# Start-up rework of the hybrid layer kernel: x loading and transposition, first input-projection block order, load hooks and PE warm-up

A Trainium2 kernel in Tile, reviewed for correctness before it was run.

## The reference

~~~python
import math
import jax, jax.numpy as jnp
from jax import lax
import numpy as np
D_MODEL = 2048
BATCH = 1
SEQ = 256
DEPTH = 1
MIX_WIDTH = D_MODEL
SSM_WIDTH = MIX_WIDTH // 2
SSM_GROUP = 16
SSM_GROUPS = SSM_WIDTH // SSM_GROUP
SSM_STATE = 64
SGU_WIDTH = MIX_WIDTH - SSM_WIDTH
SGU_HEADS = 8
SGU_HEAD_DIM = SGU_WIDTH // SGU_HEADS
SGU_CHUNK = 128
IN_WIDTH = SSM_WIDTH + 2 * SGU_WIDTH
D_FF = 4 * D_MODEL
EPS = 1e-6
DT_MIN = 1e-3
DT_MAX = 1e-1
kernel_name = "hymba_style_s5_sgu_hybrid_layer"
def rmsnorm(x, g):
    xf = x.astype(jnp.float32)
    xf = xf * lax.rsqrt(jnp.mean(xf * xf, axis=-1, keepdims=True) + EPS)
    return (xf * g.astype(jnp.float32)).astype(x.dtype)
def layernorm(x, g, b):
    xf = x.astype(jnp.float32)
    mu = jnp.mean(xf, axis=-1, keepdims=True)
    var = jnp.mean(jnp.square(xf - mu), axis=-1, keepdims=True)
    y = (xf - mu) * lax.rsqrt(var + EPS) * g.astype(jnp.float32) + b.astype(jnp.float32)
    return y.astype(x.dtype)
def _scan_combine(left, right):
    a_l, b_l = left
    a_r, b_r = right
    return a_l * a_r, a_r * b_l + b_r
def s5_mixer(u, a_re, a_im, b_re, b_im, c_re, c_im, d, log_dt, glu_w, glu_b):
    dtype = u.dtype
    bsz, seq, _ = u.shape
    uf = u.astype(jnp.float32).reshape(bsz, seq, SSM_GROUPS, SSM_GROUP)
    lam = lax.complex(a_re.astype(jnp.float32), a_im.astype(jnp.float32))
    dt = jnp.exp(log_dt.astype(jnp.float32))[:, None]
    a_bar = jnp.exp(lam * dt)
    b_mat = lax.complex(b_re.astype(jnp.float32), b_im.astype(jnp.float32))
    b_bar = ((a_bar - 1.0) / lam)[..., None] * b_mat
    bu = jnp.einsum('bsgh,gph->bsgp', uf.astype(jnp.complex64), b_bar)
    a_seq = jnp.broadcast_to(a_bar, bu.shape)
    _, states = lax.associative_scan(_scan_combine, (a_seq, bu), axis=1)
    c_mat = lax.complex(c_re.astype(jnp.float32), c_im.astype(jnp.float32))
    y = jnp.einsum('bsgp,ghp->bsgh', states, c_mat).real + d.astype(jnp.float32) * uf
    y = jax.nn.gelu(y.reshape(bsz, seq, SSM_WIDTH))
    gate = jax.nn.sigmoid(y @ glu_w.astype(jnp.float32) + glu_b.astype(jnp.float32))
    return (y * gate).astype(dtype)
def sgu_mixer(z, ln_g, ln_b, w_s, b_s):
    bsz, seq, _ = z.shape
    u, v = jnp.split(jax.nn.gelu(z), 2, axis=-1)
    v = layernorm(v, ln_g, ln_b)
    v = v.reshape(bsz, seq // SGU_CHUNK, SGU_CHUNK, SGU_HEADS, SGU_HEAD_DIM)
    causal = jnp.tril(jnp.ones((SGU_CHUNK, SGU_CHUNK), dtype=bool))
    w = jnp.where(causal[None], w_s, jnp.zeros_like(w_s))
    mixed = jnp.einsum('hts,bcshd->bcthd', w, v) + b_s.T[:, :, None]
    return u * mixed.reshape(bsz, seq, SGU_WIDTH)
def setup_inputs(seed: int = 0) -> dict:
    key = jax.random.key(seed)
    ks = jax.random.split(key, 24)
    L = DEPTH
    G, P, H = SSM_GROUPS, SSM_STATE, SSM_GROUP
    f32 = jnp.float32
    nrm = lambda k, shape: jax.random.normal(k, shape, f32)
    x = nrm(ks[0], (BATCH, SEQ, D_MODEL))
    norm_mix_g = 1.0 + 0.02 * nrm(ks[1], (L, D_MODEL))
    w_in = nrm(ks[2], (L, D_MODEL, IN_WIDTH)) * D_MODEL ** -0.5
    n = jnp.arange(P, dtype=f32)
    ssm_a_re = -0.5 + 0.01 * nrm(ks[3], (L, G, P))
    ssm_a_im = math.pi * n + 0.01 * nrm(ks[4], (L, G, P))
    ssm_b_re = nrm(ks[5], (L, G, P, H)) * (2.0 * H) ** -0.5
    ssm_b_im = nrm(ks[6], (L, G, P, H)) * (2.0 * H) ** -0.5
    ssm_c_re = nrm(ks[7], (L, G, H, P)) * (2.0 * P) ** -0.5
    ssm_c_im = nrm(ks[8], (L, G, H, P)) * (2.0 * P) ** -0.5
    ssm_d = nrm(ks[9], (L, G, H))
    ssm_log_dt = jax.random.uniform(ks[10], (L, G), f32, math.log(DT_MIN), math.log(DT_MAX))
    ssm_glu_w = nrm(ks[11], (L, SSM_WIDTH, SSM_WIDTH)) * SSM_WIDTH ** -0.5
    ssm_glu_b = 0.01 * nrm(ks[12], (L, SSM_WIDTH))
    sgu_ln_g = 1.0 + 0.02 * nrm(ks[13], (L, SGU_WIDTH))
    sgu_ln_b = 0.01 * nrm(ks[14], (L, SGU_WIDTH))
    sgu_w = nrm(ks[15], (L, SGU_HEADS, SGU_CHUNK, SGU_CHUNK)) * 0.5 * SGU_CHUNK ** -0.5
    sgu_b = 1.0 + 0.01 * nrm(ks[16], (L, SGU_HEADS, SGU_CHUNK))
    out_norm_ssm_g = 1.0 + 0.02 * nrm(ks[17], (L, SSM_WIDTH))
    out_norm_sgu_g = 1.0 + 0.02 * nrm(ks[18], (L, SGU_WIDTH))
    w_out = nrm(ks[19], (L, MIX_WIDTH, D_MODEL)) * MIX_WIDTH ** -0.5
    norm_mlp_g = 1.0 + 0.02 * nrm(ks[20], (L, D_MODEL))
    w_up = nrm(ks[21], (L, D_MODEL, D_FF)) * D_MODEL ** -0.5
    w_down = nrm(ks[22], (L, D_FF, D_MODEL)) * D_FF ** -0.5
    norm_final_g = 1.0 + 0.02 * nrm(ks[23], (D_MODEL,))
    return {"x": x, "norm_mix_g": norm_mix_g, "w_in": w_in,
            "ssm_a_re": ssm_a_re, "ssm_a_im": ssm_a_im,
            "ssm_b_re": ssm_b_re, "ssm_b_im": ssm_b_im,
            "ssm_c_re": ssm_c_re, "ssm_c_im": ssm_c_im,
            "ssm_d": ssm_d, "ssm_log_dt": ssm_log_dt,
            "ssm_glu_w": ssm_glu_w, "ssm_glu_b": ssm_glu_b,
            "sgu_ln_g": sgu_ln_g, "sgu_ln_b": sgu_ln_b,
            "sgu_w": sgu_w, "sgu_b": sgu_b,
            "out_norm_ssm_g": out_norm_ssm_g, "out_norm_sgu_g": out_norm_sgu_g,
            "w_out": w_out, "norm_mlp_g": norm_mlp_g,
            "w_up": w_up, "w_down": w_down, "norm_final_g": norm_final_g}
def reference(x, norm_mix_g, w_in, ssm_a_re, ssm_a_im, ssm_b_re, ssm_b_im,
              ssm_c_re, ssm_c_im, ssm_d, ssm_log_dt, ssm_glu_w, ssm_glu_b,
              sgu_ln_g, sgu_ln_b, sgu_w, sgu_b, out_norm_ssm_g, out_norm_sgu_g,
              w_out, norm_mlp_g, w_up, w_down, norm_final_g):
    for l in range(DEPTH):
        h = rmsnorm(x, norm_mix_g[l])
        z = h @ w_in[l]
        z_ssm = z[..., :SSM_WIDTH]
        z_sgu = z[..., SSM_WIDTH:]
        y_ssm = s5_mixer(z_ssm, ssm_a_re[l], ssm_a_im[l], ssm_b_re[l], ssm_b_im[l],
                         ssm_c_re[l], ssm_c_im[l], ssm_d[l], ssm_log_dt[l],
                         ssm_glu_w[l], ssm_glu_b[l])
        y_sgu = sgu_mixer(z_sgu, sgu_ln_g[l], sgu_ln_b[l], sgu_w[l], sgu_b[l])
        mixed = jnp.concatenate([rmsnorm(y_ssm, out_norm_ssm_g[l]),
                                 rmsnorm(y_sgu, out_norm_sgu_g[l])], axis=-1)
        x = x + mixed @ w_out[l]
        h = rmsnorm(x, norm_mlp_g[l])
        x = x + jnp.square(jax.nn.relu(h @ w_up[l])) @ w_down[l]
    return rmsnorm(x, norm_final_g)
_first_inputs = setup_inputs
def setup_inputs(seed=0):
    import zlib
    import numpy as np
    out = dict(_first_inputs(seed))
    spreads = {}
    factors = {'norm_mix_g': 3.306,
     'ssm_a_re': 200.0,
     'ssm_glu_b': 26.255,
     'sgu_ln_g': 200.0,
     'sgu_ln_b': 200.0,
     'sgu_b': 200.0,
     'out_norm_ssm_g': 73.544,
     'out_norm_sgu_g': 74.47,
     'norm_mlp_g': 14.008,
     'norm_final_g': 23.884,
     'ssm_a_im': 16.409,
     'ssm_b_re': 29.752,
     'ssm_b_im': 29.144,
     'ssm_c_re': 29.352,
     'ssm_c_im': 29.611,
     'ssm_log_dt': 17.353}
    for name, (base, spread) in spreads.items():
        noise = np.random.default_rng([zlib.crc32(name.encode()), seed]).standard_normal(out[name].shape)
        drawn = base * np.exp(spread * noise) if base else spread * noise
        out[name] = __import__('jax').numpy.asarray(drawn.astype(out[name].dtype))
    for name, factor in factors.items():
        out[name] = (out[name] * factor).astype(out[name].dtype)
    return out
_narrow_inputs = setup_inputs
def setup_inputs(seed=0):
    out = dict(_narrow_inputs(seed))
    wider = {'sgu_ln_g': 11.5,
     'sgu_ln_b': 12.0,
     'sgu_b': 8.83,
     'out_norm_ssm_g': 4.01,
     'out_norm_sgu_g': 4.0,
     'norm_final_g': 3.25}
    for name, times in wider.items():
        mean = out[name].mean()
        out[name] = (mean + times * (out[name] - mean)).astype(out[name].dtype)
    return out
_drawn_inputs = setup_inputs
def setup_inputs(seed=0):
    import zlib
    import numpy as np
    out = dict(_drawn_inputs(seed))
    spreads = {}
    factors = {}
    for name, (base, spread) in spreads.items():
        noise = np.random.default_rng([zlib.crc32(name.encode()), seed]).standard_normal(out[name].shape)
        drawn = base * np.exp(spread * noise) if base else spread * noise
        out[name] = __import__('jax').numpy.asarray(drawn.astype(out[name].dtype))
    for name, factor in factors.items():
        out[name] = (out[name] * factor).astype(out[name].dtype)
    return out
~~~

## The kernel before

This version passed the check below.

Parts that the change does not touch are left out, as marked.

~~~python
import math
from contextlib import ExitStack, nullcontext
import concourse.bass as bass
import concourse.tile as tile
from concourse import mybir
from concourse.masks import make_identity
from concourse._compat import with_exitstack
F32 = mybir.dt.float32
F32R = mybir.dt.float32r
I32 = mybir.dt.int32
BF16 = mybir.dt.bfloat16
AF = mybir.ActivationFunctionType
ALU = mybir.AluOpType
AX = mybir.AxisListType
PSUM = bass.MemoryType.PSUM
P = 128
D = 2048
S = 256
DFF = 8192
W1024 = 1024
NPAIR = 32
ROUNDS = 4
RP = NPAIR // ROUNDS
T4 = 4
NC4 = S // T4
EPS = 1e-6
MAGIC = 12582912.0
TWO_PI = 2.0 * math.pi
Z_PACE, PACE = 1.8, 4
WARMUPS = 8
def _split3(v):
    import struct
    def top(x, bits):
        m, e = math.frexp(x)
        return math.ldexp(math.floor(m * (1 << bits)) / (1 << bits), e)
    def f32(x):
        return struct.unpack("f", struct.pack("f", x))[0]
    a = top(v, 11)
    b = top(v - a, 11)
    return a, b, f32(v - a - b)
@with_exitstack
def hybrid_layer_kernel(
    ctx: ExitStack,
    tc: tile.TileContext,
    x, norm_mix_g, w_in, a_re, a_im, b_re, b_im, c_re, c_im, ssm_d, log_dt, glu_w, glu_b,
    ln_g, ln_b, sgu_w, sgu_b, ong_ssm, ong_sgu, w_out, norm_mlp_g, w_up, w_down, norm_final_g,
    out,
):
    nc = tc.nc
    V, A, T, G = nc.vector, nc.scalar, nc.tensor, nc.gpsimd
# ... lines 51 to 54 left out
    const = ctx.enter_context(tc.tile_pool(name="const", bufs=1))
    apool = ctx.enter_context(tc.tile_pool(name="apool", bufs=1))
    blkp = ctx.enter_context(tc.tile_pool(name="blkp", bufs=4))
    dpool = ctx.enter_context(tc.tile_pool(name="dpool", bufs=1, space=bass.MemoryType.DRAM))
    psa = ctx.enter_context(tc.tile_pool(name="psa", bufs=4, space=PSUM))
    wp1 = ctx.enter_context(tc.tile_pool(name="wp1", bufs=3))
    tmpool = ctx.enter_context(tc.tile_pool(name="tmpool", bufs=2))
    front = ExitStack()
    psx = front.enter_context(tc.tile_pool(name="psx", bufs=1, space=PSUM))
    pss_ = front.enter_context(tc.tile_pool(name="pss", bufs=3, space=PSUM))
    sp = front.enter_context(tc.tile_pool(name="ssmp", bufs=1))
    uid = [0]
    def nm(s):
        uid[0] += 1
        return f"{s}_{uid[0]}"
    def blk(shape, dt=F32, name="blk"):
        return blkp.tile(shape, dt, tag="blk", name=nm(name))
    acc_pools = [psa]
    def acc(shape, name="acc"):
        acc_pools.append(acc_pools.pop(0))
        return acc_pools[-1].tile(shape, F32, tag="acc", name=nm(name))
    def aux(shape, name="aux"):
        return psx.tile(shape, F32, tag="aux", name=nm(name))
    def sx(shape, name="sx"):
        return pss_.tile(shape, F32, tag="sx", name=nm(name))
    def sq2k(shape, tag, bufs, name=None):
        return sp.tile(shape, F32, tag=tag, bufs=bufs, name=nm(name or tag))
    def tmpm(shape, dt=F32, name="tmpm"):
        return tmpool.tile(shape, dt, tag="tmpm", name=nm(name))
    def tmp(shape, name="tmp"):
        return sq2k(shape, "tmp", 4, name)
    def split(hi, lo, src):
        A.activation(hi, src, AF.Copy)
        V.tensor_sub(lo, src, hi.bitcast(F32))
    bg = []
    debt = [-8.0]
    def pump(d):
        debt[0] += d
        while bg and debt[0] > 0:
            try:
                with tc.high_priority(offset=0):
                    c = next(bg[0])
                debt[0] -= c[0] + 0.4 * c[1] + 1 * c[2]
            except StopIteration:
                bg.pop(0)
    def drain_bg():
        while bg:
            pump(1e9)
    fences = []
    def fence(ins):
        fences[:] = [ins.ins] * 4
    def behind():
        return tc.issue_after(fences.pop()) if fences else nullcontext()
    KS = 2
    stream = {"pool": wp1, "fine": True, "kd": 2, "raw": 4, "d": 0.0}
    hooks = []
    def wparts(w, k0, nk, c0, places=None):
        wp, kd = stream["pool"], stream["kd"]
        for q in range(0, nk, kd):
            raw = wp.tile([P, kd, 512], F32, tag="raw", bufs=stream["raw"], name=nm("raw"))
            r0_ = (k0 + q) * P
            fine = stream.pop("fine", False)
            step = 1 if fine else kd
            for s in range(0, kd, step):
                nc.sync.dma_start(
                    raw[:, s : s + step],
                    w[r0_ + s * P : r0_ + (s + step) * P, c0 : c0 + 512].rearrange("(k p) c -> p k c", p=P),
                )
                if fine and s == 0:
                    hooks.pop(0)()
            if hooks:
                hooks.pop(0)()
            for s in range(0, kd, KS):
                if places:
                    hi, lo = places[(q + s) // KS]
                else:
                    hi = wp.tile([P, KS, 512], F32R, tag="whi", bufs=3, name=nm("whi"))
                    lo = wp.tile([P, KS, 512], F32R, tag="wlo", bufs=3, name=nm("wlo"))
                if fine:
                    for kk in range(KS):
                        split(hi[:, kk], lo[:, kk], raw[:, s + kk])
                else:
                    split(hi, lo, raw[:, s : s + KS])
                yield q + s, hi, lo
    def block_A(w, k0, nk, c0, act):
        banks = [acc([P, 2, S], "accA") for _ in range(2)]
        for kp0, hi, lo in wparts(w, k0, nk, c0):
            for m in range(4):
                o = banks[m // 2][:, m % 2]
                ms = slice(m * P, m * P + P)
                for kk in range(KS):
                    kp = kp0 + kk
                    xh, xl = act(kp)
                    first = kp == 0 and m % 2 == 0
                    with behind():
                        T.matmul(o, hi[:, kk, ms], xh, start=first, stop=False, skip_group_check=True)
                    T.matmul(o, hi[:, kk, ms], xl, start=False, stop=False, skip_group_check=True)
                    T.matmul(o, lo[:, kk, ms], xh, start=False, stop=(kp == nk - 1), skip_group_check=True)
                pump(stream["d"] / 4)
        return banks
    def block_A2(w, k0, nk, c0, act):
        banks = [acc([P, 2, S], "accA") for _ in range(4)]
        for kp0, hi, lo in wparts(w, k0, nk, c0):
            for m in range(4):
                o = banks[m]
                ms = slice(m * P, m * P + P)
                for kk in range(KS):
                    kp = kp0 + kk
                    xhl = act(kp)
                    T.matmul(o, hi[:, kk, ms], xhl, start=(kp == 0), stop=False, skip_group_check=True)
                    T.matmul(
                        o[:, 1], lo[:, kk, ms], xhl[:, 0], start=False, stop=(kp == nk - 1),
                        skip_group_check=True,
                    )
        return banks
    def block_B(w, k0, nk, c0, act):
        banks = [acc([P, 512], "accB") for _ in range(2)]
        for kp0, hi, lo in wparts(w, k0, nk, c0):
            for t in range(2):
                ts_ = slice(t * P, t * P + P)
                for kk in range(KS):
                    kp = kp0 + kk
                    xh, xl = act(kp)
                    with behind():
                        T.matmul(banks[t], xh[:, ts_], hi[:, kk], start=(kp == 0), stop=False)
                    T.matmul(banks[t], xh[:, ts_], lo[:, kk], start=False, stop=False)
                    T.matmul(banks[t], xl[:, ts_], hi[:, kk], start=False, stop=(kp == nk - 1))
                    pump(stream["d"] / 4)
        return banks
    xin = [blk([P, D], name="xin") for _ in range(2)]
    gnat = const.tile([16, P], F32, name="gnat")
    vnat = blk([40, P], name="vnat")
    anat = tmp([64, P], "anat")
    ldt_all = tmp([P, 64], "ldt_all")
    dnat = tmp([32, 4, 32], "dnat")
    def load_x(c, n=512):
        cs_ = slice(c, c + n)
        for t in range(2):
            nc.sync.dma_start(xin[t][:, cs_], x[t * P : (t + 1) * P, cs_])
    def load_small():
        nc.sync.dma_start(anat[0:32, :], a_re[0].rearrange("(q g) p -> q (g p)", g=2))
        nc.sync.dma_start(anat[32:64, :], a_im[0].rearrange("(q g) p -> q (g p)", g=2))
        nc.sync.dma_start(ldt_all, log_dt[0].partition_broadcast(P))
    def load_vecs():
        r0 = 0
        for v in (norm_mlp_g, ong_ssm, ong_sgu, glu_b):
            n = v.shape[1] // P
            nc.sync.dma_start(vnat[r0 : r0 + n, :], v[0].rearrange("(k p) -> k p", p=P))
            r0 += n
    nc.sync.dma_start(gnat, norm_mix_g[0].rearrange("(k p) -> k p", p=P))
    load_x(0, 256)
    ident = const.tile([P, P], F32, name="ident")
    make_identity(nc, ident)
    onesm = const.tile([P, P], F32, name="onesm")
    V.memset(onesm, 1.0)
    ones = onesm[:, 0:1]
    halfpi = const.tile([P, 1], F32, name="halfpi")
    V.memset(halfpi, math.pi / 2)
    eps_c = const.tile([P, 1], F32, name="eps_c")
    V.memset(eps_c, EPS)
    warm = const.tile([P, 1], F32, name="warm")
    A.activation(warm, eps_c, AF.Sin)
    vecs = const.tile([P, 56], F32, name="vecs")
    g_mix, g_mlp = vecs[:, 0:16], vecs[:, 16:32]
    g_ssm, g_sgu, gb = vecs[:, 32:40], vecs[:, 40:48], vecs[:, 48:56]
    def rstd_newton(dst, ss, scale, n):
        m = const.tile([P, n], F32, name=nm("rn_m"))
        t1 = const.tile([P, n], F32, name=nm("rn_t"))
        V.tensor_scalar(m, ss, scale, EPS, ALU.mult, ALU.add)
        V.tensor_scalar(dst.bitcast(I32), m.bitcast(I32), 1, None, ALU.logical_shift_right)
        V.tensor_scalar(dst.bitcast(I32), dst.bitcast(I32), -1, 0x5F3759DF, ALU.mult, ALU.add)
        for _ in range(3):
            V.tensor_tensor(t1, dst, dst, ALU.mult)
            V.scalar_tensor_tensor(t1, t1, -0.5, m, ALU.mult, ALU.mult)
            V.scalar_tensor_tensor(dst, t1, 1.5, dst, ALU.add, ALU.mult)
    def rstd_sqrt(dst, ss, scale, n):
        m = const.tile([P, n], F32, name=nm("rq_m"))
        t1 = const.tile([P, n], F32, name=nm("rq_t"))
        A.activation(dst, ss, AF.Sqrt, scale=scale, bias=eps_c)
        V.tensor_scalar(m, ss, scale, EPS, ALU.mult, ALU.add)
        V.reciprocal(dst, dst)
        V.tensor_tensor(t1, dst, dst, ALU.mult)
        V.scalar_tensor_tensor(t1, t1, -0.5, m, ALU.mult, ALU.mult)
        V.scalar_tensor_tensor(dst, t1, 1.5, dst, ALU.add, ALU.mult)
    pwarm = sx([P, P], "pwarm")
    for i in range(WARMUPS):
        T.matmul(pwarm, onesm, onesm, start=True, stop=True)
    def prep_vecs(dst, nat, n):
        pv = aux([P, n], "pv")
        T.transpose(pv, nat, ident[:n, :n])
        V.tensor_copy(dst, pv)
    xT = apool.tile([P, 16, 2, S], F32R, tag="xT", name="xT")
    ssx = const.tile([P, 2, 4], F32, name="ssx")
    rsx = const.tile([P, 2], F32, name="rsx")
    rsB = const.tile([P, S], F32, name="rsB")
    def prep_x(i):
        pt = acc([P, 2, S], "ptx")
        for kk in range(2):
            k = 2 * i + kk
            for t in range(2):
                T.transpose(pt[:, kk, t * P : (t + 1) * P], xin[t][:, k * P : (k + 1) * P], ident)
        for kk in range(2):
            k = 2 * i + kk
            xins[i] = A.activation(xT[:, k, 0], pt[:, kk], AF.Copy, scale=g_mix[:, k : k + 1])
            V.scalar_tensor_tensor(
                xT[:, k, 1], pt[:, kk], g_mix[:, k : k + 1], xT[:, k, 0].bitcast(F32),
                ALU.mult, ALU.subtract,
            )
    xins = {}
    def x_stats(j):
        with tc.issue_after(xins[2 * j + 1].ins):
            for t in range(2):
                junk = tmpm([P, 512], BF16, "junk")
                A.activation(
                    junk, xin[t][:, j * 512 : (j + 1) * 512], AF.Square, accum_out=ssx[:, t, j : j + 1]
                )
    def x_rstd():
        ssx1 = const.tile([P, 2], F32, name="ssx1")
        V.tensor_reduce(ssx1, ssx, AX.X, ALU.add)
        rstd_newton(rsx, ssx1, 1.0 / D, 2)
        prs_ = aux([P, S], "prs")
        for t in range(2):
            dg = tmpm([P, P], F32, "dg")
            V.tensor_scalar(dg, ident, rsx[:, t : t + 1], None, ALU.mult)
            T.matmul(prs_[:, t * P : (t + 1) * P], onesm, dg, start=True, stop=True)
        V.tensor_copy(rsB, prs_)
    def hook(*fs):
        hooks.append(lambda: [f(*a_) for f, *a_ in fs])
    prep_vecs(vecs[:, 0:16], gnat, 16)
    prep_x(0)
    hook((load_x, 256, 256))
    hook((load_x, 512), (prep_x, 1))
    hook((load_x, 1024), (prep_x, 2), (prep_x, 3))
    hook((load_x, 1536), (x_stats, 0))
    hook((load_small,), (prep_x, 4), (prep_x, 5))
    hook((x_stats, 1))
    hook((prep_x, 6), (prep_x, 7), (x_stats, 2))
    hook((x_stats, 3), (x_rstd,))
    hook((load_vecs,))
    for _ in range(3):
        hook()
    hook((prep_vecs, vecs[:, 16:56], vnat, 40))
    def act_xT(k):
        return xT[:, k, 0], xT[:, k, 1]
    Bt = sp.tile([P, 2, NPAIR, 16], F32, name="Bt")
    Ct = sp.tile([P, 2, NPAIR, 16], F32, name="Ct")
    Qb = sp.tile([P, 2, RP, 4, 2, 16], F32, name="Qb")
    Gp = sp.tile([P, RP, 2, 4, 16], F32, name="Gp")
    Tp = sp.tile([P, RP, 2, 4, 16], F32, name="Tp")
    Eg = sp.tile([P, RP, 2, NC4], F32, name="Eg")
    for z in (Qb, Tp, Eg):
        V.memset(z, 0.0)
    id16 = const.tile([32, 16], F32, name="id16")
    V.tensor_tensor(id16, ident[0:32, 0:16], ident[0:32, 16:32], ALU.add)
    gmask = const.tile([32, 2], F32, name="gmask")
    V.tensor_reduce(
        gmask, ident[0:32, 0:32].rearrange("p (g h) -> p g h", g=2), AX.X, ALU.add
    )
    cidx_i = sp.tile([P, NC4], I32, name="cidx_i")
    G.iota(cidx_i, pattern=[[1, NC4]], base=0, channel_multiplier=0)
    cidx = sp.tile([P, NC4], F32, name="cidx")
    G.tensor_copy(cidx, cidx_i)
    def t32(name):
        return sp.tile([P, 32], F32, name=nm(name))
    def s32(tag):
        return sp.tile([P, 32], F32, tag=tag, bufs=2, name=nm(tag))
    lam = sp.tile([P, 2, 32], F32, name="lam")
    lre, lim = lam[:, 0], lam[:, 1]
    dcol, frq, rho4 = t32("dcol"), t32("frq"), t32("rho4")
    chr_ = sp.tile([P, 4, 2, 32], F32, name="chr_")
    chi_ = sp.tile([P, 4, 2, 32], F32, name="chi_")
    def exact_exp(dst, src):
        xc, k, r, k1 = s32("xc"), s32("k"), s32("r"), s32("k1")
        V.tensor_scalar(xc, src, -104.0, 89.5, ALU.max, ALU.min)
        V.tensor_scalar(k, xc, 1.0 / math.log(2.0), MAGIC, ALU.mult, ALU.add)
        V.tensor_scalar(k, k, -MAGIC, None, ALU.add)
        V.scalar_tensor_tensor(r, k, -0.693359375, xc, ALU.mult, ALU.add)
        V.scalar_tensor_tensor(r, k, 2.12194440e-4, r, ALU.mult, ALU.add)
        V.tensor_scalar(dst, r, 1.0 / math.factorial(7), None, ALU.mult)
        for n in range(6, 0, -1):
            V.scalar_tensor_tensor(dst, dst, 1.0 / math.factorial(n), r, ALU.add, ALU.mult)
        V.tensor_scalar(dst, dst, 1.0, None, ALU.add)
        V.tensor_scalar(k1, k, 0.5, MAGIC, ALU.mult, ALU.add)
        V.tensor_scalar(k1, k1, -MAGIC, None, ALU.add)
        V.tensor_sub(k, k, k1)
        for kk in (k1, k):
            ki = sp.tile([P, 32], I32, tag="ki", bufs=2, name=nm("ki"))
            V.tensor_scalar(ki, kk, 127.0, None, ALU.add)
            V.tensor_scalar(ki, ki, 23, None, ALU.logical_shift_left)
            V.tensor_tensor(dst, dst, ki.bitcast(F32), ALU.mult)
    def reduce_mod(dst, src, m):
        c1, c2, c3 = _split3(m)
        n = s32("n")
        V.tensor_scalar(n, src, 1.0 / m, MAGIC, ALU.mult, ALU.add)
        V.tensor_scalar(n, n, -MAGIC, None, ALU.add)
        V.scalar_tensor_tensor(dst, n, -c1, src, ALU.mult, ALU.add)
        V.scalar_tensor_tensor(dst, n, -c2, dst, ALU.mult, ALU.add)
        V.scalar_tensor_tensor(dst, n, -c3, dst, ALU.mult, ALU.add)
    def gen_scalars():
        pa = sx([P, 64], "pa")
        T.transpose(pa, anat, ident[:64, :64])
        V.tensor_copy(lam.rearrange("p a q -> p (a q)"), pa)
        ldt = s32("ldt")
# ... lines 358 to 373 left out
        reduce_mod(r4, th, math.pi / 2)
        V.tensor_scalar(frq, r4, 2.0 / math.pi, None, ALU.mult)
        V.tensor_tensor(rho4, er, er, ALU.mult)
        V.tensor_tensor(rho4, rho4, rho4, ALU.mult)
# ... lines 378 to 381 left out
        nr, den, tq = t32("nr"), t32("den"), t32("tq")
        V.tensor_scalar(nr, ar, -1.0, None, ALU.add)
        V.tensor_tensor(den, lre, lre, ALU.mult)
        V.tensor_tensor(tq, lim, lim, ALU.mult)
# ... lines 386 to 399 left out
        ta = sp.tile([P, 2, 32], F32, name="ta")
# ... lines 401 to 408 left out
    def gen_ct():
        bcn = sp.tile([P, D], F32, tag="W1", bufs=1, name="bcn")
        for i, src in enumerate((b_re, b_im, c_re, c_im)):
            rows_ = bcn[i * 32 : (i + 1) * 32]
            if i < 2:
                nc.sync.dma_start(rows_, src[0].rearrange("(q g) p h -> q (g p h)", g=2))
            else:
                for g in range(2):
                    nc.sync.dma_start(
                        rows_.rearrange("q (c g p) -> q g c p", c=16, g=2)[:, g],
                        src[0].rearrange("(q g) c p -> q g c p", g=2)[:, g],
                    )
        for e in range(4):
            nc.sync.dma_start(dnat[:, e, :], ssm_d[0].rearrange("(q g) c -> q (g c)", g=2))
        yield 0.0, 0.0, 0.0
        bn = bcn[0:64].rearrange("r (gp h) -> r h gp", h=16)
        cn = bcn[64:128].rearrange("r (c gp) -> r c gp", c=16)
        for which in range(2):
            rs_ = slice(which * 64, (which + 1) * 64)
            for h2 in range(2):
                pc = sx([P, 8, 2, 32], "pc")
                for h8 in range(8):
                    T.transpose(
                        pc[:, h8].rearrange("p i q -> p (i q)"),
                        (bn if which == 0 else cn)[:, h2 * 8 + h8], ident[rs_, rs_],
                    )
                dst = (Bt if which == 0 else Ct)[:, :, :, h2 * 8 : (h2 + 1) * 8]
                if which == 0:
                    A.activation(
                        dst.rearrange("p i q h -> p (i q) h"), pc.rearrange("p h i q -> p (i q) h"), AF.Copy
                    )
                    yield 0.0, 0.7, 0.6
                else:
                    for i in range(2):
                        A.activation(
                            dst[:, i], pc[:, :, i].rearrange("p h q -> p q h"), AF.Copy,
                            scale=(1.0 if i == 0 else -1.0),
                        )
                    yield 0.0, 0.9, 0.6
        pd = sx([P, 32], "pd")
        T.transpose(pd, dnat.rearrange("q e c -> q (e c)"), ident[:32, :32])
        A.activation(dcol, pd, AF.Copy)
        yield 0.0, 0.1, 0.0
# ... lines 452 to 464 left out
    qcs, gcs = {}, {}
    def bc_s(ch, which, r):
        prs = slice(r * RP, (r + 1) * RP)
        return ch[:, :, which, prs].rearrange("p n q -> p q n").unsqueeze(3).to_broadcast(sh4)
    def bc_m(m, i, r):
        return m[:, i, r * RP : (r + 1) * RP].unsqueeze(2).to_broadcast(sh4)
    def gen_qprod(r):
        qcs[r] = [sq2k(sh4, "qc", 2) for _ in range(2)]
        yield from cmul(qcs[r], bc_s(chr_, 0, r), bc_s(chi_, 0, r), bc_m(Bt, 0, r), bc_m(Bt, 1, r),
                        sh4, ALU.subtract, ALU.add)
    def gen_qcopy(r):
        for i in range(2):
            for g in range(2):
                ps_ = slice(g * 64, (g + 1) * 64)
                A.activation(Qb[ps_, i, :, :, g, :], qcs[r][i][ps_], AF.Copy)
                yield 0.0, 0.5, 0.0
    def gen_w1(r):
        W1 = sp.tile([P, 2, RP, P], F32, tag="W1", bufs=1, name=nm("W1"))
        w1s[r] = W1
        for i in range(2):
            for h2 in range(2):
                pw = sx([P, 4, P], "pw")
                for k in range(4):
                    T.transpose(
                        pw[:, k], Qb[:, i, h2 * 4 + k].rearrange("p e g h -> p (e g h)"), ident
                    )
                    if k == 1:
# ... lines 492 to 494 left out
    def gen_tab(r):
        prs = slice(r * RP, (r + 1) * RP)
        cosT, sinT, rhoT = (sp.tile(sh, F32, tag=n_, bufs=(1 if n_ == "rhoT" else 2), name=nm(n_)) for n_ in ("cosT", "sinT", "rhoT"))
        tabs[r] = (cosT, sinT, rhoT)
# ... lines 499 to 528 left out
    def gen_k(r):
        prs = slice(r * RP, (r + 1) * RP)
        pk = sx([32, RP, 4, 16], "pk")
        for q in range(RP):
            for i in range(2):
                last = T.matmul(
                    pk[:, q].rearrange("p d c -> p (d c)"), Qb[:, i, q, 0].rearrange("p g h -> p (g h)"),
                    gcs[r][i][:, q, 0:4].rearrange("p d c -> p (d c)"),
                    start=(i == 0), stop=(i == 1),
                )
        fence(last)
        yield 0.0, 0.0, 1.6
        k4 = sq2k([32, RP, 4, 16], "k4", 1)
# ... lines 542 to 556 left out
    zd = dpool.tile([W1024, 4, NC4], F32, name="zd")
    yd = dpool.tile([W1024, 4, NC4], F32, name="yd")
    u2, yTs = {}, {}
    def z_out(r, bank):
# ... lines 561 to 565 left out
        rows_ = zd[r * 256 : (r + 1) * 256]
        nc.sync.dma_start(rows_.rearrange("(m p) j c -> p m j c", p=P), zst)
        u2[r] = sq2k([P, RP, NC4], "uy", 5, "u2")
        for e in range(4):
            nc.sync.dma_start(
                u2[r][e * 32 : (e + 1) * 32], rows_[:, 3 - e, :].rearrange("(q p) c -> p q c", p=32)
            )
    e63 = slice(0, NC4 - 1)
    pfs = {}
    def gen_f(r):
        pfs[r] = [sx(sh, "pf") for _ in range(2)]
        for q in range(RP):
            for i in range(2):
                T.matmul(pfs[r][i][:, q], w1s[r][:, i, q], u2[r][:, q], start=True, stop=True)
            yield 0.0, 0.0, 0.45
    def gen_rot(r):
# ... lines 582 to 590 left out
        for i in range(2):
# ... lines 592 to 596 left out
            for g in range(2):
                gs_ = slice(g * 64, (g + 1) * 64)
                V.tensor_tensor(
                    Eg[i * 64 : (i + 1) * 64, :, g, 1:], t1[gs_], t2[gs_],
                    ALU.subtract if i == 0 else ALU.add,
                )
                yield 0.6, 0.0, 0.0
    def gen_y(r):
        py = sx(sh, "py")
        for q in range(RP):
            T.matmul(
                py[:, q], Tp[:, q].rearrange("p g j c -> p (g j c)"), u2[r][:, q],
                start=(q == 0), stop=False, skip_group_check=True,
            )
            if q % 2 == 1:
                yield 0.0, 0.0, 0.45
        for g in range(2):
            for q in range(RP):
                last = T.matmul(
                    py[g * 64 : (g + 1) * 64, q], Gp[:, q, g].rearrange("p j c -> p (j c)"), Eg[:, q, g],
                    start=False, stop=True, skip_group_check=True,
                )
        fence(last)
        yield 0.0, 0.0, 1.6
        yst = sq2k(sh, "zst", 2, "yst")
        A.activation(yst, py, AF.Gelu_apprx_tanh)
        rows_ = yd[r * 256 : (r + 1) * 256]
        for g in range(2):
            for j in range(4):
                p0 = g * 64 + j * 16
                nc.sync.dma_start(
                    rows_[:, j, :].rearrange("(q g p) c -> g p q c", g=2, p=16)[g], yst[p0 : p0 + 16]
                )
        yTs[r] = sq2k([P, 2, 4, NC4], "uy", 5, "yT")
        nc.sync.dma_start(yTs[r], rows_.rearrange("(m p) j c -> p m j c", p=P))
        yield 0.0, 0.5, 0.0
    def zip_gens(*gens):
        gens = list(gens)
        while gens:
            for g_ in list(gens):
                try:
                    yield next(g_)
                except StopIteration:
                    gens.remove(g_)
    bg += [gen_scalars(), gen_ct(), gen_qprod(0), gen_qcopy(0), gen_w1(0), gen_tab(0), gen_gprod(0),
           gen_gcopy(0), gen_k(0), gen_qprod(1), gen_qcopy(1), gen_tab(1), gen_gprod(1)]
    stream["d"] = Z_PACE
    for n in range(2):
        banks = block_A(w_in, 0, 16, n * 512, act_xT)
        for i, bank in enumerate(banks):
            z_out(n * 2 + i, bank)
    def gen_lane(r):
        if r > 0:
            yield from gen_gcopy(r)
            yield from gen_k(r)
            if r < 3:
                yield from gen_qcopy(r + 1)
                yield from gen_gprod(r + 1)
                yield from gen_tab(r + 1)
        if r < 3:
            yield from gen_w1(r + 1)
        if r < 2:
            yield from gen_qprod(r + 2)
    def gen_rest():
        for r in range(4):
            yield from gen_f(r)
            yield from zip_gens(gen_rot(r), gen_lane(r))
            yield from gen_y(r)
    bg.append(gen_rest())
    stream["d"] = PACE
    lngw = blk([P, 2, W1024], name="lngw")
    nc.sync.dma_start(lngw[:, 0], ln_g[0].partition_broadcast(P))
    wbuf = blk([P, 2, 8, P], name="wbuf")
    wraw = wbuf[:, 0]
    nc.sync.dma_start(wraw, sgu_w.rearrange("h t s -> t h s"))
    G.affine_select(
        out=wraw, in_=wraw, pattern=[[0, 8], [-1, P]], compare_op=ALU.is_ge, fill=0.0,
# ... lines 674 to 679 left out
    bhi, blo = wbuf[0:8, 1, 3:6].bitcast(F32R), brow.bitcast(F32R)
    nc.sync.dma_start(brow[:, 0], ln_b.rearrange("o (h t) -> (o h) t", h=8))
    nc.sync.dma_start(brow[:, 2], sgu_b)
    vn = blk([P, 2, W1024], name="vn")
    for n in range(2):
        banks = block_B(w_in, 0, 16, 2048 + n * 512, act_xT)
        for t in range(2):
            A.activation(
                vn[:, t, n * 512 : (n + 1) * 512], banks[t], AF.Gelu_apprx_tanh, scale=rsx[:, t : t + 1]
            )
        if n == 0:
            for h2 in range(2):
                pw = aux([P, 4, P], "pwt")
                for h in range(4):
                    T.transpose(pw[:, h], wraw[:, h2 * 4 + h], ident)
                A.activation(wT[:, h2 * 4 : (h2 + 1) * 4], pw, AF.Copy)
            rw = const.tile([P, 8], F32, name="rw")
            rw8 = const.tile([P, 8, 8], F32, name="rw8")
            V.tensor_reduce(rw8, wraw.rearrange("p h (a b) -> p h a b", b=16), AX.X, ALU.add)
            V.tensor_reduce(rw, rw8, AX.X, ALU.add)
            pr = aux([8, P], "pr")
            T.transpose(pr, rw, ident)
            A.activation(brow[:, 1], pr, AF.Copy)
            split(bhi, blo, brow)
            halves = ((bhi, bhi, blo, None, None), (bhi, blo, bhi, bhi, blo))
            for side in range(2):
                for i, half in enumerate(halves[side]):
                    if half is not None:
                        which = 0 if side == 0 else (1 if i < 3 else 2)
                        nc.gpsimd.dma_start(
                            rows[i : i + 1, side].rearrange("o (h t) -> o h t", h=8), half[:, which]
                        )
    def gen_ln():
        for t in range(2):
            st = const.tile([P, 2, 6], F32, name=nm("bnst"))
            for n in range(2):
                V.bn_stats(st[:, n], vn[:, t, n * 512 : (n + 1) * 512])
            mv = const.tile([P, 2], F32, name=nm("bnmv"))
            V.bn_aggr(mv, st)
            rv = const.tile([P, 1], F32, name=nm("bnrs"))
# ... lines 720 to 727 left out
    for n in range(2):
        banks = block_A(w_in, 0, 16, 1024 + n * 512, act_xT)
        for i in range(2):
            m0 = n * 4 + i * 2
            um = uT[:, m0 : m0 + 2]
            V.tensor_tensor(um, banks[i], rsB.unsqueeze(1).to_broadcast([P, 2, S]), ALU.mult)
            A.activation(um, um, AF.Gelu_apprx_tanh)
    hl = apool.tile([P, 2, 8, 2, S], F32R, tag="xT", name="hl")
    yhl, bhl = hl[:, 0], hl[:, 1]
    def rms_stats(sq_of, dst, nm_):
        tot = tmpool.tile([P, 2, S], F32, tag="sqt", bufs=1, name=nm("sqt"))
# ... lines 739 to 745 left out
        for t in range(2):
            T.matmul(pss[:, t : t + 1], tot[:, 0, t * P : (t + 1) * P], ones, start=True, stop=True)
        V.tensor_copy(dst, pss)
    for h2 in range(4):
        pm = acc([P, 2, S], "pm")
        for hh in range(2):
            h = h2 * 2 + hh
            hs = slice(h * P, (h + 1) * P)
            T.matmul(
                pm[:, hh].rearrange("p (c t) -> p c t", c=2), rows[:, 0, hs],
                rows[:, 1, hs].unsqueeze(1).to_broadcast([5, 2, P]),
                start=True, stop=False, skip_group_check=True,
            )
            for c in range(2):
                T.matmul(
                    pm[:, hh, c * P : (c + 1) * P], vn[:, c, hs], wT[:, h],
                    start=False, stop=True, skip_group_check=True,
                )
        V.tensor_tensor(uT[:, h2 * 2 : h2 * 2 + 2], pm, uT[:, h2 * 2 : h2 * 2 + 2], ALU.mult)
# ... lines 765 to 771 left out
    ssb = const.tile([P, 2], F32, name="ssb")
    rsb = const.tile([P, 2], F32, name="rsb")
    rms_stats(lambda h2, sq: A.activation(sq, uT[:, h2 * 2 : h2 * 2 + 2], AF.Square), ssb, "b")
    rstd_newton(rsb, ssb, 1.0 / W1024, 2)
    x2 = []
    for t in range(2):
        xt = blk([P, D], name="x2")
        nc.sync.dma_start(xt, x[t * P : (t + 1) * P, :])
        x2.append(xt)
    def wout_half(kt0, act, rs):
        for n in range(4):
            banks = block_B(w_out, kt0, 8, n * 512, act)
            for t in range(2):
                sl = x2[t][:, n * 512 : (n + 1) * 512]
                V.scalar_tensor_tensor(sl, banks[t], rs[:, t : t + 1], sl, ALU.mult, ALU.add)
            yield n
    for _ in wout_half(8, lambda k: (bhl[:, k, 0], bhl[:, k, 1]), rsb):
        pass
    drain_bg()
    stream["d"] = 0.0
    for r in range(4):
        A.activation(yhl[:, 2 * r : 2 * r + 2, 0], yTs[r].rearrange("p m j c -> p m (j c)"), AF.Copy)
# ... lines 794 to 799 left out
    for n in range(2):
        banks = block_A(glu_w, 0, 8, n * 512, lambda k: (yhl[:, k, 0], yhl[:, k, 1]))
        for i in range(2):
            gt = tmpm([P, 2, 4, NC4], F32, "gt")
            for mm in range(2):
                m = n * 4 + i * 2 + mm
                A.activation(
                    gt[:, mm].rearrange("p j c -> p (j c)"), banks[i][:, mm], AF.Sigmoid,
                    bias=gb[:, m : m + 1],
                )
# ... lines 810 to 821 left out
    ssa = const.tile([P, 2], F32, name="ssa")
    rsa = const.tile([P, 2], F32, name="rsa")
# ... lines 824 to 829 left out
    ss2 = const.tile([P, 2, 4], F32, name="ss2")
    x2T = apool.tile([P, 16, 2, S], F32R, tag="xT", name="x2T")
    for n in wout_half(0, lambda k: (ahl[k // 4][:, k % 4, 0], ahl[k // 4][:, k % 4, 1]), rsa):
        for t in range(2):
            junk = tmpm([P, 512], F32, "junk2")
            A.activation(junk, x2[t][:, n * 512 : (n + 1) * 512], AF.Square, accum_out=ss2[:, t, n : n + 1])
        for k2 in range(2):
            pt = sx([P, 2, S], "ptx2")
            for kk in range(2):
                k = n * 4 + k2 * 2 + kk
                for t in range(2):
                    T.transpose(pt[:, kk, t * P : (t + 1) * P], x2[t][:, k * P : (k + 1) * P], ident)
            for kk in range(2):
                k = n * 4 + k2 * 2 + kk
# ... lines 844 to 848 left out
    ss2s = const.tile([P, 2], F32, name="ss2s")
    V.tensor_reduce(ss2s, ss2, AX.X, ALU.add)
    rs2 = const.tile([P, 2], F32, name="rs2")
    rstd_newton(rs2, ss2s, 1.0 / D, 2)
    rs2q = const.tile([P, 2], F32, name="rs2q")
    V.tensor_tensor(rs2q, rs2, rs2, ALU.mult)
    front.close()
    psm = ctx.enter_context(tc.tile_pool(name="psm", bufs=4, space=PSUM))
    acc_pools[:] = [psa] * 4 + [psm] * 4
    mp = ctx.enter_context(tc.tile_pool(name="mlp", bufs=1))
    gfin = mp.tile([P, D], F32, name="gfin")
    nc.sync.dma_start(gfin, norm_final_g.partition_broadcast(P))
    dacc = mp.tile([P, 2, D], F32, name="dacc")
    ss3 = const.tile([P, 2, 8], F32, name="ss3")
    V.memset(ss3, 0.0)
    def last_add(t, c, cw, bank):
        d_ = dacc[:, t, c : c + cw]
        V.scalar_tensor_tensor(d_, bank, rs2q[:, t : t + 1], d_, ALU.mult, ALU.add)
        junk = mp.tile([P, 512], F32, tag="rl", bufs=2, name=nm("junk3"))
# ... lines 868 to 871 left out
    NF = 4
    for f in range(NF):
        hT = []
        for cb in range(4):
            banks = block_A2(w_up, 0, 16, f * 2048 + cb * 512, lambda k: x2T[:, k])
            ht = mp.tile([P, 4, 2, S], F32R, tag="hT", bufs=6, name=nm("hT"))
            for i in range(2):
                rl = mp.tile([P, 2, S], F32, tag="rl", bufs=2, name=nm("rl"))
                sq = mp.tile([P, 2, S], F32, tag="sqm", bufs=2, name=nm("sqm"))
                cr = mp.tile([P, 2, S], F32, tag="cr", bufs=2, name=nm("cr"))
# ... lines 882 to 911 left out
    big = apool.tile([P, 4, 2, KS, 512], F32R, tag="xT", name="wlast")
# ... lines 913 to 916 left out
    for t in range(2):
# ... lines 918 to 930 left out
        s3 = const.tile([P, 1], F32, name=nm("s3"))
        r3 = const.tile([P, 1], F32, name=nm("r3"))
# ... lines 933 to 943 left out
_INS = ["x", "norm_mix_g", "w_in", "ssm_a_re", "ssm_a_im", "ssm_b_re", "ssm_b_im", "ssm_c_re",
# ... lines 945 to 947 left out
_OUTS = [((1, 256, 2048), "float32")]
def kernel(**inputs):
# ... lines 950 to 956 left out
    for name in _INS:
        a = _np.ascontiguousarray(inputs[name])
        arrays[f"in_{name}_dram"] = a
        args.append(nc.dram_tensor(f"in_{name}_dram", a.shape, _mybir.dt.from_np(a.dtype), kind="ExternalInput").ap())
    for i, (shape, dtype) in enumerate(_OUTS):
        dt = _mybir.dt.from_np(_np.dtype(dtype))
        args.append(nc.dram_tensor(f"out_{i}_dram", shape, dt, kind="ExternalOutput").ap())
# ... lines 964 to 969 left out
~~~

## The change

The change shortens the kernel's start. It loads x in 256-column pieces, each just ahead of its use, and splits the first loads between the sync and scalar queues. Each pair of x chunks is transposed between the matmuls of the preceding K step, and the first K step is reordered so that the PE can begin on the first half of the weights. Extra dummy matmuls keep the PE clock up, and the row statistics of x move to the end of the first projection block.

~~~diff
--- before.py
+++ after.py
@@ -107,8 +107,9 @@
         return tc.issue_after(fences.pop()) if fences else nullcontext()
     KS = 2
     stream = {"pool": wp1, "fine": True, "kd": 2, "raw": 4, "d": 0.0}
     hooks = []
+    mids = []
     def wparts(w, k0, nk, c0, places=None):
         wp, kd = stream["pool"], stream["kd"]
         for q in range(0, nk, kd):
             raw = wp.tile([P, kd, 512], F32, tag="raw", bufs=stream["raw"], name=nm("raw"))
@@ -131,26 +132,39 @@
                     hi = wp.tile([P, KS, 512], F32R, tag="whi", bufs=3, name=nm("whi"))
                     lo = wp.tile([P, KS, 512], F32R, tag="wlo", bufs=3, name=nm("wlo"))
                 if fine:
                     for kk in range(KS):
-                        split(hi[:, kk], lo[:, kk], raw[:, s + kk])
+                        with tc.issue_after((gmix_in if kk == 0 else xins[0]).ins):
+                            split(hi[:, kk], lo[:, kk], raw[:, s + kk])
                 else:
                     split(hi, lo, raw[:, s : s + KS])
                 yield q + s, hi, lo
     def block_A(w, k0, nk, c0, act):
         banks = [acc([P, 2, S], "accA") for _ in range(2)]
+        def product(m, kk, which, kp, hi, lo):
+            wt = (hi, hi, lo)[which][:, kk, m * P : m * P + P]
+            return T.matmul(
+                banks[m // 2][:, m % 2], wt, act(kp)[which == 1],
+                start=(kp == 0 and m % 2 == 0 and which == 0), stop=(kp == nk - 1 and which == 2),
+                skip_group_check=True,
+            )
         for kp0, hi, lo in wparts(w, k0, nk, c0):
+            if kp0 == 0 and len(mids) == 7:
+                for kk in range(KS):
+                    for which in (0, 2, 1):
+                        for m in range(4):
+                            last = product(m, kk, which, kk, hi, lo)
+                    if kk == 0:
+                        mids.pop(0)(last)
+                pump(stream["d"])
+                continue
             for m in range(4):
-                o = banks[m // 2][:, m % 2]
-                ms = slice(m * P, m * P + P)
                 for kk in range(KS):
-                    kp = kp0 + kk
-                    xh, xl = act(kp)
-                    first = kp == 0 and m % 2 == 0
-                    with behind():
-                        T.matmul(o, hi[:, kk, ms], xh, start=first, stop=False, skip_group_check=True)
-                    T.matmul(o, hi[:, kk, ms], xl, start=False, stop=False, skip_group_check=True)
-                    T.matmul(o, lo[:, kk, ms], xh, start=False, stop=(kp == nk - 1), skip_group_check=True)
+                    for which in range(3):
+                        with behind() if which == 0 else nullcontext():
+                            last = product(m, kk, which, kp0 + kk, hi, lo)
+                if m == 1 and mids:
+                    mids.pop(0)(last)
                 pump(stream["d"] / 4)
         return banks
     def block_A2(w, k0, nk, c0, act):
         banks = [acc([P, 2, S], "accA") for _ in range(4)]
@@ -186,12 +200,12 @@
     vnat = blk([40, P], name="vnat")
     anat = tmp([64, P], "anat")
     ldt_all = tmp([P, 64], "ldt_all")
     dnat = tmp([32, 4, 32], "dnat")
-    def load_x(c, n=512):
-        cs_ = slice(c, c + n)
+    def load_x(c, engines=(nc.sync, nc.sync)):
+        cs_ = slice(c, c + 256)
         for t in range(2):
-            nc.sync.dma_start(xin[t][:, cs_], x[t * P : (t + 1) * P, cs_])
+            engines[t].dma_start(xin[t][:, cs_], x[t * P : (t + 1) * P, cs_])
     def load_small():
         nc.sync.dma_start(anat[0:32, :], a_re[0].rearrange("(q g) p -> q (g p)", g=2))
         nc.sync.dma_start(anat[32:64, :], a_im[0].rearrange("(q g) p -> q (g p)", g=2))
         nc.sync.dma_start(ldt_all, log_dt[0].partition_broadcast(P))
@@ -200,10 +214,10 @@
         for v in (norm_mlp_g, ong_ssm, ong_sgu, glu_b):
             n = v.shape[1] // P
             nc.sync.dma_start(vnat[r0 : r0 + n, :], v[0].rearrange("(k p) -> k p", p=P))
             r0 += n
-    nc.sync.dma_start(gnat, norm_mix_g[0].rearrange("(k p) -> k p", p=P))
-    load_x(0, 256)
+    load_x(0, (nc.sync, nc.scalar))
+    nc.scalar.dma_start(gnat, norm_mix_g[0].rearrange("(k p) -> k p", p=P))
     ident = const.tile([P, P], F32, name="ident")
     make_identity(nc, ident)
     onesm = const.tile([P, P], F32, name="onesm")
     V.memset(onesm, 1.0)
@@ -236,24 +250,30 @@
         V.tensor_tensor(t1, dst, dst, ALU.mult)
         V.scalar_tensor_tensor(t1, t1, -0.5, m, ALU.mult, ALU.mult)
         V.scalar_tensor_tensor(dst, t1, 1.5, dst, ALU.add, ALU.mult)
     pwarm = sx([P, P], "pwarm")
-    for i in range(WARMUPS):
-        T.matmul(pwarm, onesm, onesm, start=True, stop=True)
+    def keep_warm(n):
+        for _ in range(n):
+            T.matmul(pwarm, onesm, onesm, start=True, stop=True)
+    keep_warm(WARMUPS)
     def prep_vecs(dst, nat, n):
         pv = aux([P, n], "pv")
         T.transpose(pv, nat, ident[:n, :n])
-        V.tensor_copy(dst, pv)
+        return V.tensor_copy(dst, pv)
     xT = apool.tile([P, 16, 2, S], F32R, tag="xT", name="xT")
     ssx = const.tile([P, 2, 4], F32, name="ssx")
     rsx = const.tile([P, 2], F32, name="rsx")
     rsB = const.tile([P, S], F32, name="rsB")
-    def prep_x(i):
+    def prep_x(i, after=None):
         pt = acc([P, 2, S], "ptx")
-        for kk in range(2):
-            k = 2 * i + kk
-            for t in range(2):
-                T.transpose(pt[:, kk, t * P : (t + 1) * P], xin[t][:, k * P : (k + 1) * P], ident)
+        for t in range(2):
+            with tc.issue_after(after.ins) if after else nullcontext():
+                for kk in range(2):
+                    k = 2 * i + kk
+                    tr = T.transpose(pt[:, kk, t * P : (t + 1) * P], xin[t][:, k * P : (k + 1) * P], ident)
+            if i == 0:
+                with tc.issue_after(tr.ins):
+                    keep_warm(2)
         for kk in range(2):
             k = 2 * i + kk
             xins[i] = A.activation(xT[:, k, 0], pt[:, kk], AF.Copy, scale=g_mix[:, k : k + 1])
             V.scalar_tensor_tensor(
@@ -279,18 +299,16 @@
             T.matmul(prs_[:, t * P : (t + 1) * P], onesm, dg, start=True, stop=True)
         V.tensor_copy(rsB, prs_)
     def hook(*fs):
         hooks.append(lambda: [f(*a_) for f, *a_ in fs])
-    prep_vecs(vecs[:, 0:16], gnat, 16)
+    gmix_in = prep_vecs(vecs[:, 0:16], gnat, 16)
     prep_x(0)
-    hook((load_x, 256, 256))
-    hook((load_x, 512), (prep_x, 1))
-    hook((load_x, 1024), (prep_x, 2), (prep_x, 3))
-    hook((load_x, 1536), (x_stats, 0))
-    hook((load_small,), (prep_x, 4), (prep_x, 5))
-    hook((x_stats, 1))
-    hook((prep_x, 6), (prep_x, 7), (x_stats, 2))
-    hook((x_stats, 3), (x_rstd,))
+    hook()
+    for i in range(1, 8):
+        hook((load_x, i * 256))
+        mids.append(lambda last, i=i: prep_x(i, last))
+    hook((load_small,))
+    hook()
     hook((load_vecs,))
     for _ in range(3):
         hook()
     hook((prep_vecs, vecs[:, 16:56], vnat, 40))
@@ -642,8 +660,12 @@
            gen_gcopy(0), gen_k(0), gen_qprod(1), gen_qcopy(1), gen_tab(1), gen_gprod(1)]
     stream["d"] = Z_PACE
     for n in range(2):
         banks = block_A(w_in, 0, 16, n * 512, act_xT)
+        if n == 0:
+            for j in range(4):
+                x_stats(j)
+            x_rstd()
         for i, bank in enumerate(banks):
             z_out(n * 2 + i, bank)
     def gen_lane(r):
         if r > 0:
~~~

## The check

The check is the build for the chip, then a run in the instruction-level simulator with its race detector on. The run must end, and the outputs must be finite and agree with the reference within bounds. The ways it can end:

A. it passes
B. a data race: two accesses to the same memory (SBUF, PSUM or DRAM) that nothing orders, a PSUM bank conflict among them
C. a semaphore race: a wait that different increments can meet, or an increment or clear that is not ordered with a wait and can change what the wait sees
D. deadlock or hang: instructions wait on each other for ever, whether the build finds the cycle, the simulator stops, or the run times out
E. NaN or inf turns up in an output or on the way
F. wrong values: finite, but they differ from the reference by more than the check allows
G. a read of memory that was never written or still holds another tile's data, or an access out of bounds
H. the build refuses the kernel: no space, an operand or instruction that the hardware rules do not allow, or a check of the builder such as low-precision accumulation
I. the chip stops the program with an error

## The review, before the run

**Least trusted place: the small parameter loads against the background generators.** `wparts` pops one hook per trip with `kd` 2, and two on the first (fine) trip. The new hook list is: empty, `load_x` for i=1..7, `load_small`, empty, `load_vecs`, three empties, `prep_vecs`.

- q=0 takes the empty hook and i=1.
- q=2, 4, 6, 8, 10 and 12 take i=2..7.
- q=14 takes `load_small`. In the old list it came at q=6.

The background work does not follow the hooks. It starts when `debt` turns positive. `debt = [-8.0]` and `Z_PACE` = 1.8 are unchanged, and each trip adds 1.8 in total.

- The first trip now does this in one `pump(stream["d"])`, giving -6.2.
- After kp0=2, 4 and 6 the debt is -4.4, -2.6 and -0.8.
- In trip kp0=8, m=0 gives -0.35 and m=1 gives +0.10. `next(bg[0])` then runs.

`bg[0]` is `gen_scalars()`. Before any yield it executes `T.transpose(pa, anat, ident[:64, :64])`. The only writes of `anat` are the two DMAs in `load_small`, which is still three trips away (q=14).

Tile derives dependencies from trace order. The transpose therefore has no producer, and the later DMA becomes a write after that read. `anat` is a `tmp` tile with no write behind it, so the read hits memory never written or not owned by the tile. `high_priority` cannot help, because it changes scheduling and not which access was traced first. `ldt_all` comes from the same hook and is exposed too if `gen_scalars` reads it in its early steps. The old order was safe: the load was traced at q=6 and the first read at kp0=8.

**x pieces.** `prep_x(i)` reads columns 256i to 256i+255. `load_x(i*256)` is traced in the `wparts` step of the same trip that calls `prep_x(i)`. `mids` yields i=1 in trip 0 and i=2..7 in trips kp0=2..12. Each runs one trip before `act_xT` reads k=2i and 2i+1. Safe.

**Accumulation in the first block.** With `which` in (0, 2, 1), `start` is set only for kp=0, even m, which=0. The Trainium skill's page "PSUM — Partial Sum Buffer" says a starting matmul clears the written-bits of its whole bank over the quadrants written. m=0 therefore clears bank 0 before m=1 writes its other half, and m=2 does the same for bank 1. The first products of m=1 and m=3 overwrite, since the bits there are clear, and every later product accumulates. `(hi, hi, lo)[which]` and `act(kp)[which == 1]` give hi·xh, hi·xl and lo·xh, as before. `stop` still falls on the last lo product.

**PSUM slots.** The `acc` tag has four slots. Two hold the block's banks, and the `ptx` tiles rotate through the other two as ACT and DVE drain them. No slot cycle.

**Ordering edges.** The transposes of `prep_x(i, last)` follow an earlier matmul, and only later matmuls need their result. The split edges point back to `gmix_in` and `xins[0]`, both traced earlier. No cycle.

**Warm-up.** `keep_warm` writes only `pwarm`, with start set, and nobody reads it. PE order covers the rewrites.

**Statistics.** `x_stats(0..3)` and `x_rstd` now run after the n=0 block and before `z_out`. All of `xin` is loaded and `xins` is filled by then. `rsx` is next used in the later `block_B`.

**Vector parameters.** `load_vecs` comes at n=1 q=2 and `prep_vecs` at n=1 q=10. The load precedes the transpose, and the MLP, SSM and SGU gains are used later.

**Queues.** `nc.scalar.dma_start` is an ordinary HWDGE load, with dependencies tracked by Tile.

If the unwritten read were tolerated, NaN would follow. If the builder caught it through the missing slot, the failure would be a refusal or a deadlock.

A: 9%, B: 2%, C: 1%, D: 9%, E: 6%, F: 2%, G: 64%, H: 6%, I: 1%

Forecast: G

## The result

The version read memory that it had not written, or went out of bounds.

~~~text
RuntimeError: Attempt to read data for sbuf tensor ldt_all_5_89 (id: 11) accessed memory that's uninitialized
~~~

## The repair

A later version passed the same check. Against the failing version:

~~~diff
--- before.py
+++ after.py
@@ -78,20 +78,21 @@
     def sx(shape, name="sx"):
         return pss_.tile(shape, F32, tag="sx", name=nm(name))
     def sq2k(shape, tag, bufs, name=None):
         return sp.tile(shape, F32, tag=tag, bufs=bufs, name=nm(name or tag))
     def tmpm(shape, dt=F32, name="tmpm"):
         return tmpool.tile(shape, dt, tag="tmpm", name=nm(name))
     def tmp(shape, name="tmp"):
         return sq2k(shape, "tmp", 4, name)
     def split(hi, lo, src):
-        A.activation(hi, src, AF.Copy)
+        h_ = A.activation(hi, src, AF.Copy)
         V.tensor_sub(lo, src, hi.bitcast(F32))
+        return h_
     bg = []
     debt = [-8.0]
     def pump(d):
         debt[0] += d
         while bg and debt[0] > 0:
             try:
                 with tc.high_priority(offset=0):
                     c = next(bg[0])
                 debt[0] -= c[0] + 0.4 * c[1] + 1 * c[2]
@@ -105,18 +106,19 @@
         fences[:] = [ins.ins] * 4
     def behind():
         return tc.issue_after(fences.pop()) if fences else nullcontext()
     KS = 2
     stream = {"pool": wp1, "fine": True, "kd": 2, "raw": 4, "d": 0.0}
     hooks = []
     mids = []
     def wparts(w, k0, nk, c0, places=None):
         wp, kd = stream["pool"], stream["kd"]
+        first_hi = None
         for q in range(0, nk, kd):
             raw = wp.tile([P, kd, 512], F32, tag="raw", bufs=stream["raw"], name=nm("raw"))
             r0_ = (k0 + q) * P
             fine = stream.pop("fine", False)
             step = 1 if fine else kd
             for s in range(0, kd, step):
                 nc.sync.dma_start(
                     raw[:, s : s + step],
                     w[r0_ + s * P : r0_ + (s + step) * P, c0 : c0 + 512].rearrange("(k p) c -> p k c", p=P),
@@ -128,21 +130,22 @@
             for s in range(0, kd, KS):
                 if places:
                     hi, lo = places[(q + s) // KS]
                 else:
                     hi = wp.tile([P, KS, 512], F32R, tag="whi", bufs=3, name=nm("whi"))
                     lo = wp.tile([P, KS, 512], F32R, tag="wlo", bufs=3, name=nm("wlo"))
                 if fine:
                     for kk in range(KS):
                         with tc.issue_after((gmix_in if kk == 0 else xins[0]).ins):
-                            split(hi[:, kk], lo[:, kk], raw[:, s + kk])
+                            first_hi = split(hi[:, kk], lo[:, kk], raw[:, s + kk])
                 else:
-                    split(hi, lo, raw[:, s : s + KS])
+                    with tc.issue_after(first_hi.ins) if first_hi and mids else nullcontext():
+                        split(hi, lo, raw[:, s : s + KS])
                 yield q + s, hi, lo
     def block_A(w, k0, nk, c0, act):
         banks = [acc([P, 2, S], "accA") for _ in range(2)]
         def product(m, kk, which, kp, hi, lo):
             wt = (hi, hi, lo)[which][:, kk, m * P : m * P + P]
             return T.matmul(
                 banks[m // 2][:, m % 2], wt, act(kp)[which == 1],
                 start=(kp == 0 and m % 2 == 0 and which == 0), stop=(kp == nk - 1 and which == 2),
                 skip_group_check=True,
@@ -276,19 +279,19 @@
         for kk in range(2):
             k = 2 * i + kk
             xins[i] = A.activation(xT[:, k, 0], pt[:, kk], AF.Copy, scale=g_mix[:, k : k + 1])
             V.scalar_tensor_tensor(
                 xT[:, k, 1], pt[:, kk], g_mix[:, k : k + 1], xT[:, k, 0].bitcast(F32),
                 ALU.mult, ALU.subtract,
             )
     xins = {}
     def x_stats(j):
-        with tc.issue_after(xins[2 * j + 1].ins):
+        with tc.issue_after(xins[7].ins):
             for t in range(2):
                 junk = tmpm([P, 512], BF16, "junk")
                 A.activation(
                     junk, xin[t][:, j * 512 : (j + 1) * 512], AF.Square, accum_out=ssx[:, t, j : j + 1]
                 )
     def x_rstd():
         ssx1 = const.tile([P, 2], F32, name="ssx1")
         V.tensor_reduce(ssx1, ssx, AX.X, ALU.add)
         rstd_newton(rsx, ssx1, 1.0 / D, 2)
@@ -298,21 +301,21 @@
             V.tensor_scalar(dg, ident, rsx[:, t : t + 1], None, ALU.mult)
             T.matmul(prs_[:, t * P : (t + 1) * P], onesm, dg, start=True, stop=True)
         V.tensor_copy(rsB, prs_)
     def hook(*fs):
         hooks.append(lambda: [f(*a_) for f, *a_ in fs])
     gmix_in = prep_vecs(vecs[:, 0:16], gnat, 16)
     prep_x(0)
     hook()
     for i in range(1, 8):
-        hook((load_x, i * 256))
+        hook((load_x, i * 256), *([(load_small,)] if i == 4 else []))
         mids.append(lambda last, i=i: prep_x(i, last))
-    hook((load_small,))
+    hook()
     hook()
     hook((load_vecs,))
     for _ in range(3):
         hook()
     hook((prep_vecs, vecs[:, 16:56], vnat, 40))
     def act_xT(k):
         return xT[:, k, 0], xT[:, k, 1]
     Bt = sp.tile([P, 2, NPAIR, 16], F32, name="Bt")
     Ct = sp.tile([P, 2, NPAIR, 16], F32, name="Ct")
~~~

## Which parts matter

Each of these was run through the same check:

- only the part of the repair at lines 87 to 89 (from `A.activation(hi, src, AF.Copy)`) of the failing version: read memory that it had not written, or went out of bounds, as before
- only the part of the repair at lines 114 to 114 (from `for q in range(0, nk, kd):`) of the failing version: read memory that it had not written, or went out of bounds, as before
- only the part of the repair at lines 285 to 285 (from `with tc.issue_after(xins[2 * j + 1].ins):`) of the failing version: read memory that it had not written, or went out of bounds, as before
- only the part of the repair at lines 307 to 309 (from `hook((load_x, i * 256))`) of the failing version: passed the check

## Why

The fault is where `load_small` sits in the hook list. The change replaces the old hooks with `hook()`, seven hooks of the form `hook((load_x, i * 256))`, and only then `hook((load_small,))`. `load_small` holds the only shown writes of `anat` and `ldt_all`; for the latter it is `nc.sync.dma_start(ldt_all, log_dt[0].partition_broadcast(P))`.

`wparts` pops two hooks on its first, fine trip and one on every later trip, each before that trip's matmuls. At q=0 it takes the empty hook and `load_x` for i=1. At q=2, 4, 6, 8, 10 and 12 it takes i=2 to 7. `load_small` comes at q=14. In the earlier kernel it was the fifth hook and came at q=6.

The reader is not driven by the hooks. `pump` advances `bg[0]`, which is `gen_scalars()`, once the debt is positive. The debt starts at `-8.0`, and each trip of the first block adds `Z_PACE`, 1.8, in the old and the new version alike. After the trips kp0 = 0, 2, 4 and 6 it stands at -0.8. In trip kp0 = 8 the m=0 call brings it to -0.35 and the m=1 call to +0.10, so the generator is entered there. The read of `ldt_all` was therefore traced ahead of the q=14 hook that writes it.

Tile takes dependencies from the order in which accesses are traced. With the read first, nothing produces its data, and the later DMA is merely a write that must follow the read. No wait can repair that order. The simulator then refused the read: `Attempt to read data for sbuf tensor ldt_all_5_89 (id: 11) accessed memory that's uninitialized`.

In the repair, the part at lines 307 to 309 passes alone. It attaches `load_small` to the hook of `load_x` for i=4, which is popped at q=6, one trip before the generator can start. It also turns the old `load_small` hook into an empty one, so `load_vecs` and `prep_vecs` keep their trips. This is a cure: the write is again traced before the read, so the read gets a real producer and a wait on it.

The parts at lines 87 to 89, line 114 and line 285, each alone, failed as before. They return the split instruction, declare `first_hi`, and make the statistics follow `xins[7]`. The edge built from `first_hi` in the non-fine split was not run alone, but the passing run did without it. None of these is needed for the check.

Some points stay open. The line that reads `ldt_all` is not shown; it most likely lies in the omitted part after `ldt = s32("ldt")`. In the shown code `T.transpose(pa, anat, ident[:64, :64])` comes before that line and reads `anat`, which has the same fault, yet the tool named `ldt_all`. That read may have executed earlier on another engine, or have been met earlier by the simulator; the evidence does not say. It also does not show whether the read lies in the generator's first step or in a later one before q=14.

## On a chip

Yes, by the code: the read has no producer, so the state-space scalars would be computed from whatever bytes SBUF held, and the later DMA would fill a tile already consumed. The likely result is wrong output with no error raised; no run on a chip is shown.

## The review in hindsight

The review was right. What decided it was laying two schedules side by side: the hook count that puts `load_small` at q=14, and the debt count that reaches +0.10 in trip kp0 = 8. It also compared the old list, where the load was traced at q=6, which explains why the earlier kernel passed and where the repair puts the load back.

It built its case on `anat`, whose read is visible, while the tool named `ldt_all`. It did list `ldt_all` as exposed "if `gen_scalars` reads it in its early steps", and the read itself is in omitted lines, so this is a difference of tile and not of cause.

## What to carry to other kernels

When loads hang on one counter and their readers on another, as with a hook list and a debt-driven generator, count both in trips and check that each write is traced before its first read. Splitting one load into more pieces, each with its own entry, can shift the later entries of such a list, including entries that have nothing to do with the split. Tile orders accesses as they are traced, so a load traced after its reader supplies it nothing. A small parameter load deserves this count as much as the large streams do.
